# A change to a kernel

A Trainium2 kernel in Tile. Each change is traced through the code before it is run; then its result is given, and at the end why.

## The inputs

From the reference program:

~~~python
D_MODEL = 1024
BATCH = 1
SEQ = 256
DEPTH = 2
GRID_W = 64
CTX_LEN = 256
HEAD_DIM = 64
ROPE_BASE = 10000.0
Q_BLOCK = 128
NORM_EPS = 1e-6
LN_EPS = 1e-5
CONV_CH = D_MODEL // 2
CONV_WIDTH = 31
GQA_HEADS = (D_MODEL // 2) // HEAD_DIM
GQA_KV_HEADS = GQA_HEADS // 4
GQA_GROUP = GQA_HEADS // GQA_KV_HEADS
GQA_Q_W = GQA_HEADS * HEAD_DIM
GQA_KV_W = GQA_KV_HEADS * HEAD_DIM
EVEN_IN = 2 * CONV_CH + GQA_Q_W + 2 * GQA_KV_W
EVEN_MIX = CONV_CH + GQA_Q_W
DIFF_HEADS = D_MODEL // (2 * HEAD_DIM)
DIFF_V_DIM = 2 * HEAD_DIM
DIFF_QK_W = DIFF_HEADS * 2 * HEAD_DIM
ODD_IN = 3 * DIFF_QK_W
FFN_DIM = (7 * D_MODEL) // 2
N_EXPERTS = 8
TOP_K = 2
N_EVEN = (DEPTH + 1) // 2
N_ODD = DEPTH // 2
kernel_name = 'hybrid_conv_gqa_diffattn_moe_dit'
_drawn_inputs = setup_inputs
def setup_inputs(seed: int = 0) -> dict:
    key = jax.random.key(seed)
    ks = iter(jax.random.split(key, 32))
    f32 = jnp.float32
    D, F = D_MODEL, FFN_DIM
    def nrm(shape, scale):
        return jax.random.normal(next(ks), shape, f32) * scale
    def gain(shape):
        return 1.0 + nrm(shape, 0.02)
    return {
        'x': nrm((BATCH, SEQ, D), 1.0),
        'c': nrm((BATCH, D), 1.0),
        'ctx': nrm((BATCH, CTX_LEN, D), 1.0),
        'c_ctx': nrm((D,), 1.0),
        'ada_w': nrm((DEPTH, D, 6 * D), 0.5 * D ** -0.5),
        'ada_b': nrm((DEPTH, 6 * D), 0.02),
        'norm1_g': gain((DEPTH, D)),
        'norm2_g': gain((DEPTH, D)),
        'ev_w_in': nrm((N_EVEN, D, EVEN_IN), D ** -0.5),
        'ev_conv_w': nrm((N_EVEN, CONV_WIDTH, CONV_CH), CONV_WIDTH ** -0.5),
        'ev_ln_g': gain((N_EVEN, CONV_CH)),
        'ev_ln_b': nrm((N_EVEN, CONV_CH), 0.02),
        'ev_q_norm_g': gain((N_EVEN, HEAD_DIM)),
        'ev_k_norm_g': gain((N_EVEN, HEAD_DIM)),
        'ev_w_out': nrm((N_EVEN, EVEN_MIX, D), EVEN_MIX ** -0.5),
        'ev_ffn_wg': nrm((N_EVEN, D, F), D ** -0.5),
        'ev_ffn_wu': nrm((N_EVEN, D, F), D ** -0.5),
        'ev_ffn_wd': nrm((N_EVEN, F, D), F ** -0.5),
        'od_w_in': nrm((N_ODD, D, ODD_IN), D ** -0.5),
        'od_lam': nrm((N_ODD, 4, HEAD_DIM), 0.1),
        'od_subln_g': gain((N_ODD, DIFF_V_DIM)),
        'od_w_out': nrm((N_ODD, DIFF_HEADS * DIFF_V_DIM, D), (DIFF_HEADS * DIFF_V_DIM) ** -0.5),
        'od_router_w': nrm((N_ODD, D, N_EXPERTS), D ** -0.5),
        'od_moe_wg': nrm((N_ODD, N_EXPERTS, D, F), D ** -0.5),
        'od_moe_wu': nrm((N_ODD, N_EXPERTS, D, F), D ** -0.5),
        'od_moe_wd': nrm((N_ODD, N_EXPERTS, F, D), F ** -0.5),
        'final_norm_g': gain((D,)),
    }
def setup_inputs(seed=0):
    import zlib
    import numpy as np
    out = dict(_drawn_inputs(seed))
    spreads = {}
    factors = {'norm1_g': 5.401,
     'norm2_g': 3.923,
     'ev_ln_g': 8.0,
     'ev_ln_b': 8.0,
     'ev_q_norm_g': 8.0,
     'ev_k_norm_g': 8.0,
     'od_lam': 3.533,
     'od_subln_g': 8.0,
     'final_norm_g': 2.783}
    for name, (base, spread) in spreads.items():
        noise = np.random.default_rng([zlib.crc32(name.encode()), seed]).standard_normal(out[name].shape)
        drawn = base * np.exp(spread * noise) if base else spread * noise
        out[name] = __import__('jax').numpy.asarray(drawn.astype(out[name].dtype))
    for name, factor in factors.items():
        out[name] = (out[name] * factor).astype(out[name].dtype)
    return out
~~~

## The kernel

This version passes the check below. Parts that the changes do not touch are left out, as marked.

~~~python
import math
from contextlib import ExitStack
import numpy as np
import concourse.bass as bass
import concourse.tile as tile
from concourse import mybir
from concourse.masks import make_identity
F32 = mybir.dt.float32
F32R = mybir.dt.float32r
I32 = mybir.dt.int32
AF = mybir.ActivationFunctionType
OP = mybir.AluOpType
# ... lines 13 to 17 left out
class Stream:
    def __init__(self, nc, pool, source, order, raw):
# ... lines 20 to 23 left out
        self.tiles, self.left, self.parts = {}, {}, {}
        self.free = [(f"whi{i}", f"wlo{i}") for i in range(4)]
        self.home = set(self.free)
        self.slot = {}
# ... lines 28 to 31 left out
        if order is not None:
# ... lines 33 to 35 left out
            self.late = next((i for i, k in enumerate(self.dmas) if k[0] == "g"), 0) + 9
# ... lines 37 to 48 left out
    def once(self, pair, keep, far=True):
        if self.order is not None:
            t = tuple(pair)
            self.rawfree.append(t)
            if not keep:
                self.single.add(id(t))
                self.hold.append(t)
# ... lines 56 to 76 left out
        self.tiles[key] = t
        self.born[key] = self.ticks
        self.left[key] = 2
    def pump(self, n=10 ** 9):
        while self.rawfree and self.count < min(len(self.dmas), n):
            self.rawfree.sort(key=lambda t: id(t) in self.far)
            late = id(self.rawfree[0]) in self.far
            key = next(k for i, k in enumerate(self.dmas) if k not in self.born and (not late or i >= self.late))
            self.count += 1
            self.load(key)
    def used(self, key, n=1):
        self.left[key] -= n
        if self.left[key] == 0 and id(self.tiles[key]) not in self.single:
            self.rawfree.append(self.tiles[key])
        if self.order is not None:
            self.pump()
    def raw(self, key):
        self.log.append(("n", key))
        if self.order is None and key not in self.tiles:
# ... lines 96 to 101 left out
    def split(self, key, half):
# ... lines 103 to 105 left out
        if isinstance(t, tuple):
            n = len(t) // 2
            src = t[half * n:(half + 1) * n]
        else:
            src = [t[:, half * 1024:(half + 1) * 1024]]
# ... lines 111 to 114 left out
        for i, x in enumerate(src):
            self.nc.scalar.copy(hi[:, i * n:(i + 1) * n], x)
        self.parts[key, half] = (hi, lo)
        self.slot[key, half] = tags
        self.pending.append((key, src, hi, lo))
    def low(self):
        while self.pending:
            key, src, hi, lo = self.pending.pop(0)
            n = 1024 // len(src)
            for i, x in enumerate(src):
# ... lines 125 to 127 left out
    def step(self, n=1):
# ... lines 129 to 132 left out
        while n > 0 and self.free and self.next_split < len(self.splits):
            key, half = self.splits[self.next_split]
            if key not in self.tiles or self.ticks - self.born[key] < self.lag:
                return
            self.split(key, half)
            self.next_split += 1
            n -= 1
    def get(self, key, half):
        self.log.append(("s", key, half))
        if self.order is None:
            if key not in self.tiles:
                self.load(key)
            self.split(key, half)
            self.low()
        else:
            while (key, half) not in self.parts:
                k = self.splits[self.next_split]
                if k[0] not in self.tiles:
                    self.low()
                self.split(*k)
                self.next_split += 1
        if any(r[2] is self.parts[key, half][0] for r in self.pending):
            self.low()
        return self.parts[key, half]
    def done(self, key, *halves):
        for h in halves:
            self.parts.pop((key, h))
            tags = self.slot.pop((key, h))
            if tags in self.home:
                self.free.append(tags)
def build(nc, tc, a, out, order, dbg=None, stop=None):
    ctx = ExitStack()
    pool = ctx.enter_context(tc.tile_pool(name="sb", bufs=1))
    psum = ctx.enter_context(tc.tile_pool(name="ps", bufs=1, space=bass.MemoryType.PSUM))
# ... lines 167 to 169 left out
    PB = {"mm": 4, "tr": 2, "av": 1, "ad": 1}
# ... lines 171 to 176 left out
    def SM(n, name="sm", dt=F32):
        return pool.tile([128, n], dt, name=name, tag=f"sm{n}_{dt}", bufs={1: 16, 8: 18}.get(n, 12))
    dump = (lambda n, t: dbg(n, t)) if dbg else (lambda n, t: None)
    mm = nc.tensor.matmul
    def mm3(o, L, R, first, last):
        mm(o, L[0], R[0], start=first, stop=False)
        mm(o, L[0], R[1], start=False, stop=False)
        mm(o, L[1], R[0], start=False, stop=last)
# ... lines 185 to 188 left out
    BLOCKS = {"ada": 4, "adq": 8, "wout": 4, "fg": 8, "fu": 8, "fd": 2, "odin": 8, "g": 4, "u": 4, "d": 2}
# ... lines 190 to 202 left out
    ws = Stream(nc, pool, source, order, raws)
# ... lines 204 to 217 left out
    load_x(0)
    dq(rows[16:20], a["ev_ln_g"].rearrange("b (k p) -> (b k) p", p=128))
    dq(rows[20:24], a["ev_ln_b"].rearrange("b (k p) -> (b k) p", p=128))
    load_x(1)
    dq(prm[0:96], a["ada_b"].rearrange("l (k p) -> (l k) p", p=128))
    dq(prm[96:112], a["norm1_g"].rearrange("l (k p) -> (l k) p", p=128))
    dq(prm[112:128], a["norm2_g"].rearrange("l (k p) -> (l k) p", p=128))
    ws.start(2)
    load_x(2)
    load_x(3)
    ws.start()
    spare("p", "p", "p", "p", bufs=4, far=False)
    spare("pthi", "pthi", "ptlo", "ptlo", bufs=2, far=False)
    ropc = T([128, 2, 2, 64], "ropc")
    cwn = T([31, 512], "cwn", tag="b4")
    gq = T([128, 64], "gq")
    gk = T([128, 64], "gk")
    rw = T([128, 8, 8], "rw")
    def bc(t, src, n):
        nc.scalar.dma_start(t, bass.AP(tensor=src.tensor, offset=src.offset, ap=[[0, 128], [1, n]]))
    def late_inputs():
        nc.scalar.dma_start(cwn, a["ev_conv_w"][0])
        nc.scalar.dma_start(ropc, a["rope"])
        bc(gq, a["ev_q_norm_g"], 64)
        bc(gk, a["ev_k_norm_g"], 64)
        nc.scalar.dma_start(cst, a["cst"])
        nc.scalar.dma_start(rw, a["od_router_w"][0].rearrange("(k p) n -> p k n", p=128))
    U = cst[:, 0:128]
    iota = cst[:, 128:256]
    rev = cst[:, 256:264]
    iota8 = cst[:, 264:272]
    ident = T([128, 128], "ident")
    make_identity(nc, ident)
    nc.vector.memset(mhalf, -0.5)
    def tr(o, i):
        nc.tensor.transpose(o, i, ident[:i.shape[0], :i.shape[0]])
    p = PS("tr")
    tr(p[:, 0:24], rows)
    tr(p[:, 128:256], prm)
    prmT = T([128, 128], "prmT")
    s32 = T([128, 8, 32], "s32")
    nc.vector.memset(s32, 0.0)
    nc.scalar.activation(s32[:, :, 0:2].rearrange("p k s -> p s k"), p[:, 0:16].rearrange("p (s k) -> p s k", s=2), AF.Silu)
    nc.vector.tensor_copy(lnT, p[:, 16:24])
    nc.vector.tensor_copy(prmT, p[:, 128:256])
    mod = {}
    def ada_half(l, m, half, tag="ad", evac="ad"):
        if half == 0:
            mod[l, m] = T([128, 8, 2], f"mod{l}{m}")
        t = mod[l, m]
        ps = PS(tag)
        for kk in range(2):
            key = ("ada", l, m * 4 + half * 2 + kk)
            for i, x in enumerate(ws.raw(key)):
                mm(ps[32 * i:32 * i + 32], s32[:, kk * 4 + i, :], x, start=kk == 0, stop=kk == 1)
            ws.used(key, 2)
        yield
        row = W("row")
        nc.scalar.copy(row, ps)
        yield
        ps = PS(evac)
        for j in range(4):
            tr(ps[:, j * 128:(j + 1) * 128], row[:, j * 128:(j + 1) * 128])
        yield
        b0 = l * 48 + m * 8 + half * 4
        bias = prmT[:, b0:b0 + 4].unsqueeze(2).to_broadcast([128, 4, 2])
        o = t[:, half * 4:half * 4 + 4]
        nc.vector.tensor_reduce(o, ps.rearrange("p (j g s) -> p j s g", j=4, g=4)[:, :, 0:2], op=OP.add, axis=AX.X)
        nc.vector.tensor_tensor(o, o, bias, op=OP.add)
        yield
# ... lines 288 to 293 stand in the diff
                next(g)
            except StopIteration:
                return False
        return True
    def norm_cols(l, which):
        g = prmT[:, 96 + 16 * which + 8 * l:96 + 16 * which + 8 * l + 8].unsqueeze(2).to_broadcast([128, 8, 2])
        A = T([128, 8, 2], f"nA{l}{which}")
        nc.vector.scalar_tensor_tensor(A, mod[l, 1 + 3 * which], 1.0, g, op0=OP.add, op1=OP.mult)
        return A, mod[l, 3 * which]
    def gates(l, m, ns, g):
        for s in range(ns):
            for h in range(2):
                p = PS("tr")
                for j in range(4):
                    c = mod[l, m][:, h * 4 + j, s:s + 1]
                    mm(p[:, j * 128:(j + 1) * 128], c.to_broadcast([128, 128]), ident, start=True, stop=True)
                nc.scalar.copy(g[s][:, h * 512:(h + 1) * 512], p)
                yield
    def powm(src, n, scale, eps):
        v = SM(n, "v")
        nc.vector.tensor_scalar(v, src, scale, eps, op0=OP.mult, op1=OP.add)
        r = SM(n, "r")
        nc.gpsimd.tensor_tensor(r, v, mhalf[:, :n], op=OP.pow)
        return r
    def rms_rows(ts, xn):
        ss, rs = {}, {}
        n = len(ts)
        for i in range(n + 2):
            if i < n:
                ss[i] = SM(1, "ss")
                nc.scalar.activation(xn[i], X[ts[i]], AF.Square, accum_out=ss[i])
            if 1 <= i <= n:
                rs[i - 1] = powm(ss.pop(i - 1), 1, 1.0 / D, 1e-6)
            if i >= 2:
                nc.vector.tensor_scalar(xn[i - 2], X[ts[i - 2]], rs.pop(i - 2), None, op0=OP.mult)
            yield
    def xn_tiles(n):
        c = [T([128, 2, 1024], "xnA", tag="cA")] + ([T([128, 2, 1024], "xnB", tag="cB")] if n > 2 else [])
        return [c[i // 2][:, i % 2, :] for i in range(n)]
    def norm_T(xn, AB, hi, lo, dst=None, tags=("mm",), ks=range(8)):
        A, B = AB
        n = len(xn)
        prev = None
        for k in ks:
            p = PS(tags[k % len(tags)])
            for t in range(n):
                tr(p[:, t * 128:(t + 1) * 128], xn[t][:, k * 128:(k + 1) * 128])
            h = W("h", n * 128) if dst is None else dst[:, k]
            if n == 2 and k % 2:
                nc.vector.tensor_scalar(h, p[:, 0:256], A[:, k, 0:1], B[:, k, 0:1], op0=OP.mult, op1=OP.add)
            else:
                nc.scalar.activation(h[:, 0:256], p[:, 0:256], AF.Identity, scale=A[:, k, 0:1], bias=B[:, k, 0:1])
            if n > 2:
                nc.vector.tensor_scalar(h[:, 256:512], p[:, 256:512], A[:, k, 1:2], B[:, k, 1:2], op0=OP.mult,
                                        op1=OP.add)
            if hi is not None:
                if prev is not None:
                    parts(hi[:, k - 1, :], lo[:, k - 1, :], prev)
                prev = h
            yield
        if hi is not None:
            parts(hi[:, ks[-1], :], lo[:, ks[-1], :], prev)
    def norm_into(xn, AB, h, use, ks=range(8)):
        for i, _ in enumerate(norm_T(xn, AB, *h, tags=("tr", "tr", "av"), ks=ks)):
            ws.step()
            if i >= 2:
                use(ks[i - 2])
        use(ks[-2])
        use(ks[-1])
    def new_h(name):
        return (T([128, 8, 512], name + "hi", F32R, tag="hThi"), T([128, 8, 512], name + "lo", F32R, tag="hTlo"))
    xn = xn_tiles(4)
    run(rms_rows(range(2), xn[:2]))
    hT = new_h("hT")
    A = T([128, 8, 2], "nA00")
    B = T([128, 8, 2], "nB00")
# ... lines 370 to 372 left out
    def quarter(q):
        ps = PS("ad")
        for i in range(2):
            key = ("adq", 1 - i, q)
            blocks = ws.raw(key)
            for k in range(8):
                mm(ps[32 * (k % 4):32 * (k % 4) + 32, i * 256:i * 256 + 256], s32[:, k, :],
# ... lines 380 to 385 left out
        ps = PS("ad")
# ... lines 387 to 392 left out
        for i, o in enumerate((A, B)):
# ... lines 394 to 398 left out
    def ag_w(kind, jj):
        return [[t.rearrange("p (k n) -> p k n", k=4) for t in ws.get(("win", kind, jj), h)] for h in range(2)]
# ... lines 401 to 410 left out
    ba = [PS("mm") for _ in range(4)]
    una, ung = [[], []], [[], []]
    def use(k, which=(0, 1)):
        if k % 4 == 0:
            for i, u in enumerate((una, ung)):
                u[k // 4] = [t.rearrange("p (k n) -> p k n", k=4) for t in ws.get(("win", i, 0), k // 4)]
# ... lines 417 to 474 left out
    def conv_p():
# ... lines 476 to 491 left out
        for i, (j, w) in enumerate(todo):
# ... lines 493 to 524 left out
    def ag1():
        for i in (1, 0):
            u = ag_w(i, 1)
            for j in (2, 3):
                o = PS("ad")
# ... lines 530 to 541 left out
    half = lambda ap, h: ap.rearrange("... (x h i) -> ... x h i", x=2, h=2)[..., h, :]
    nc.gpsimd.tensor_scalar(gq, gq, 0.125, None, op0=OP.mult)
    for i, g in enumerate((gq, gk)):
# ... lines 545 to 565 left out
    un = [[t.rearrange("p (k n) -> p k n", k=4) for t in ws.get(("win", 3, 0), h)] for h in range(2)]
# ... lines 567 to 645 left out
    bq = [PS("av"), PS("mm"), PS("mm"), PS("mm")]
    un = [[t.rearrange("p (k n) -> p k n", k=2) for t in ws.get(("win", 2, i // 2), i % 2)] for i in range(4)]
# ... lines 648 to 693 left out
    fillers = [ada(0, 2), ada(0, 4), ada(0, 3)]
    def fill(n):
        while n > 0 and fillers:
            if run(fillers[0], 1):
                n -= 1
            else:
                fillers.pop(0)
# ... lines 701 to 710 left out
    def ev_A(i):
# ... lines 712 to 714 left out
        st[i] = sc = PS("mm")[:, :nk]
# ... lines 716 to 738 left out
    def ev_D(i):
# ... lines 740 to 742 left out
        if h % 4 == 0:
            st["av"] = PS("av")
        o = st["av"][:, h % 4 * 128:h % 4 * 128 + 128].rearrange("p (g d) -> p g d", g=2)
        for b in range(nb):
            mm3(o, [x[:, b, :] for x in hl], [vv[q][:, 4 - nb + b] for q in range(2)], b == 0, b == nb - 1)
    def ev_E(t, g):
        r = SM(4, "rc")
        nc.vector.reciprocal(r, st["sum", t][:, g * 4:g * 4 + 4])
        on = W("on", 256)
        nc.vector.tensor_tensor(heads(on), st["av"].rearrange("p (h g d) -> p h g d", h=4, g=2)[:, :, g],
                                r.unsqueeze(2).to_broadcast([128, 4, 64]), op=OP.mult)
        yield
        p = PS("mm")[:, 0:256]
# ... lines 756 to 774 left out
        r = powm(mv[:, :, 1], 4, 1.0, 1e-5)
        yield
        for t in range(4):
            nc.vector.tensor_scalar(yn[0][:, t], yn[0][:, t], mv[:, t, 0:1], r[:, t:t + 1], op0=OP.subtract,
                                    op1=OP.mult)
    def conv_silu():
        for j in range(4):
            p = PS("tr")
            for t in range(4):
                tr(p[:, t * 128:(t + 1) * 128], yn[0][:, t, j * 128:(j + 1) * 128])
            cs = W("cs")
            nc.scalar.activation(cs, p, AF.Silu, scale=lnT[:, j:j + 1], bias=lnT[:, 4 + j:5 + j])
            parts(cat[0][:, j, :], cat[1][:, j, :], cs)
            yield
    ws.lag = 5
    lng = conv_ln()
    n = len(units)
    evs = None
    for i in range(n + 8):
        if 0 < i < 7:
            run(ag2, 1)
        if i < n:
            ev_A(i)
        if 3 <= i < n + 3:
            ev_C(i - 3)
        if 2 <= i < n + 2:
            ev_exp(i - 2)
        if evs is not None:
            run(evs, 1)
        if 1 <= i < n + 1:
            ev_max(i - 1)
        if 4 <= i < n + 4:
            ev_parts(i - 4)
        if 5 <= i < n + 5:
            ev_D(i - 5)
            if i % 4 == 0:
                evs = ev_E((i - 5) // 8, (i - 5) // 4 % 2)
        run(qlast, 1)
        ws.step()
        rest = conv(2, 1 + i % 2)
        if i < 6:
            run(ag2, 1)
        if i == 9:
            run(ag2)
            cat[:] = new_h("cat")
        if i >= 9:
            fill(2 if i >= 16 and i % 3 == 0 else 1)
        if i >= 34:
            conv_rest()
            rest = False
        if not rest:
            run(lng, 1 + i % 2)
    dump("ypad", ypad)
    dump("qT", qT[0][0].bitcast(F32))
    dump("kT", kT[0].bitcast(F32))
    dump("cathi", cat[0].bitcast(F32))
    conv_rest()
    run(lng)
    fill(10 ** 6)
    ws.lag = 0
    sil = conv_silu()
    def residual(t, c0, c1, ps, g, eng=None):
        tmp = pool.tile([128, 512], F32, name="tmp", tag="p", bufs=4)
        nc.vector.tensor_tensor(tmp, ps, g[t // 2][:, c0:c1], op=OP.mult)
        (eng or nc.gpsimd).tensor_tensor(X[t][:, c0:c1], X[t][:, c0:c1], tmp, op=OP.add)
    extra = [("b4", "b6")]
    ws.more(extra)
    for t in range(4):
        X[t] = T([128, 1024], f"x{t}")
# ... lines 844 to 850 stand in the diff
    def w_out(half_, kk, t, bank, un, first, last):
        for kt in range(2):
            k = kk * 2 + kt
            mm3(bank, [x[:, k, t * 128:(t + 1) * 128] for x in cat], [x[:, kt, :] for x in un],
                first and kt == 0, last and kt == 1)
    def w_out_w(half_, kk):
        return [t.rearrange("p (k n) -> p k n", k=2) for t in ws.get(("wout", 0, half_, kk // 2), kk % 2)]
    bo = [PS("mm") for _ in range(4)]
    for i, kk in enumerate((2, 3, 0, 1)):
        un = w_out_w(0, kk)
        for t in range(4):
            w_out(0, kk, t, bo[t], un, i == 0, i == 3)
        ws.done(("wout", 0, 0, kk // 2), kk % 2)
        ws.step()
# ... lines 865 to 876 stand in the diff
            w_out(1, kk, t, bank, uns[kk], i == 0, i == 3)
            if t == 3:
                ws.done(("wout", 0, 1, kk // 2), kk % 2)
# ... lines 880 to 885 stand in the diff
        dump(f"x1_{t}", X[t])
    if stop == "mix0":
# ... lines 888 to 904 stand in the diff
        b = {}
        hi = lo = None
        if c < 14:
            hi = pool.tile([128, 2, 512], F32R, name="hidhi", tag=f"b{c % 2}", bufs=1)
            lo = pool.tile([128, 2, 512], F32R, name="hidlo", tag=f"b{2 + c % 2}", bufs=1)
            hid[c] = (hi, lo)
            sg = {}
            for kind in ("fg", "fu"):
                lead = c == 0 and kind == "fg"
                if not lead:
                    un = [[t.rearrange("p (k n) -> p k n", k=4) for t in ws.get((kind, c), h)] for h in range(2)]
                for j in range(2):
                    p = first[j] if lead else PS("mm")
                    for k in range(0 if lead else 8):
                        mm3(p, [t[:, k % 4, j * 128:(j + 1) * 128] for t in un[k // 4]],
                            [t[:, k, :] for t in h2], k == 0, k == 7)
                    if j == 1:
                        ws.done((kind, c), 0, 1)
                    if kind == "fg":
                        sg[j] = pool.tile([128, 512], F32, name="silu", tag=("pthi", "ptlo")[j], bufs=2)
                        nc.scalar.activation(sg[j], p, AF.Silu)
                    else:
                        nc.vector.tensor_tensor(sg[j], p, sg[j], op=OP.mult)
                        parts(hi[:, j, :], lo[:, j, :], sg[j])
                    if c == 0:
                        run(gg, 1)
                    elif j == 0:
                        fill(1)
                    ws.step(1 + j)
        if c >= 1:
            hl = hid.pop(c - 1)
            un = [ws.get(("fd", c - 1), h) for h in range(2)]
            i = 0
            for t in range(4):
                for o in range(2):
                    p = PS(("tr", "tr", "av")[i % 3])
                    for f in range(2):
                        mm3(p, [x[:, f, t * 128:(t + 1) * 128] for x in hl],
                            [x[:, o * 512:(o + 1) * 512] for x in un[f]], f == 0, f == 1)
                    residual(t, o * 512, o * 512 + 512, p, g, nc.vector if c == 14 else None)
                    i += 1
                    if i in (2, 4):
                        ws.step()
                    if i == 6 or i == 3 and c % 3 == 0:
# ... lines 949 to 954 stand in the diff
        if c == 13:
            ws.fewer(extra)
        if c == 14:
# ... lines 958 to 964 stand in the diff
        ctx.close()
# ... lines 966 to 973 stand in the diff
    ropq = T([128, 2, 2, 64], "ropq", tag="CSG")
    nc.gpsimd.tensor_scalar(ropq, ropc, 0.125, None, op0=OP.mult)
    gl = T([128, 128], "gl")
    def lam():
        lamb = W("lamb", 256)
        bc(lamb, a["od_lam"], 256)
        bc(gl, a["od_subln_g"], 128)
        yield
        lt = W("lt", 128)
        lr = SM(2, "lr")
        for i in range(2):
            nc.vector.tensor_tensor(lt[:, 64 * i:64 * i + 64], lamb[:, 128 * i:128 * i + 64],
                                    lamb[:, 128 * i + 64:128 * i + 128], op=OP.mult)
        nc.vector.tensor_reduce(lr, lt.rearrange("p (i n) -> p i n", i=2), op=OP.add, axis=AX.X)
        le = SM(2, "le")
        nc.scalar.activation(le, lr, AF.Exp)
        nc.vector.tensor_tensor(nlam, le[:, 1:2], le[:, 0:1], op=OP.subtract)
        nc.vector.tensor_scalar(nlam, nlam, -LAM_INIT, None, op0=OP.add)
        nc.vector.tensor_scalar(gl, gl, 1.0 - LAM_INIT, None, op0=OP.mult)
        yield
    clock, plan = [0], {}
    def at(t, fn, frees=False):
        plan.setdefault(t, []).append((not frees, fn))
    def beat():
        for _, fn in sorted(plan.pop(clock[0], []), key=lambda e: e[0]):
            fn()
        clock[0] += 1
    q1 = lambda g: [qall[:, g % 2, i] for i in range(2)]
    k1, v1 = {}, {}
    nturn = [0]
    def rotate(g, w, t0, src, t):
        r = turned[:, nturn[0] % 2]
        nturn[0] += 1
        def first():
            if t0 == 0:
                rop = (ropq, ropc)[w]
                tmp = W("rt")
                for i in range(2):
                    sl = slice(i * 256, i * 256 + 256)
                    rope(r[:, sl], src(i), rop[:, 0, i], rop[:, 1, i], 4, tmp[:, sl])
            else:
                nc.scalar.copy(r, src(None))
        hold = []
        def turn():
            p = PS("tr")
            hold.append(p)
            for h in range(2):
                for i in range(2):
                    tr(p[:, h * 256 + i * 128:h * 256 + i * 128 + 128], r[:, i * 256 + h * 128:i * 256 + h * 128 + 128])
        def last():
            pv = hold[0].rearrange("p (h n) -> p h n", h=2)
            if w == 0:
                parts(*[x.rearrange("p (h n) -> p h n", h=2) for x in q1(g)], pv)
            else:
                parts(*[x[:, :, t0 * 128:t0 * 128 + 256] for x in k1[g]], pv)
        d = 1 if t0 else 2
        at(t, first, True)
        at(t + d, turn)
        at(t + d + 1, last, True)
    def k_tiles(g):
        k1[g] = [T([128, 2, 512], f"k1{i}", F32R, tag=f"b{(g % 2) * 2 + i}") for i in range(2)]
    def v_tiles(g):
        v1[g] = [T([128, 4, 256], f"v1{i}", F32R, tag=f"b{4 + (g % 2) * 2 + i}") for i in range(2)]
    def proj_w(g, w):
        return [[t.rearrange("p (k n) -> p k n", k=4) for t in ws.get(("odin", w, g), h)] for h in range(2)]
    def proj_mm(o, un, t, k):
        mm3(o, [x[:, k, t * 128:(t + 1) * 128] for x in h3], [x[:, k % 4, :] for x in un[k // 4]], k == 0, k == 7)
    def proj1(g, skip=False):
        for w, nt in ((0, 2), (1, 4), (2, 4)):
# ... lines 1043 to 1046 left out
            for t in range(2 if lead else 0, nt):
                if t % 2 == 0:
                    b = PS("mm")
# ... lines 1050 to 1068 left out
    def od_A(J):
        g, h, t = units1[J]
        st1[J] = []
        for c in range(2):
            rs = slice(c * 64, c * 64 + 64)
            sc = PS("mm")
            mm3(sc, [x[rs, h * 256 + t * 128:h * 256 + t * 128 + 128] for x in q1(g)], [x[rs, h, :] for x in k1[g]],
                True, True)
            st1[J].append(sc)
    def od_exp(J):
        nm = [row_max(sc) for sc in st1[J]]
        st1[J] = [row_exp(sc, m) for sc, m in zip(st1[J], nm)]
    def od_B(J):
        (p0, m0), (p1, m1) = st1[J]
        r = SM(2, "r01")
        nc.vector.reciprocal(r[:, 0:1], m0)
        nc.vector.reciprocal(r[:, 1:2], m1)
        nc.vector.tensor_tensor(r[:, 1:2], r[:, 1:2], nlam, op=OP.mult)
        nc.gpsimd.tensor_scalar(p0, p0, r[:, 0:1], 0.0, op0=OP.mult, op1=OP.add)
        st1[J] = (p0, p1, r)
    def od_B2(J):
        p0, p1, r = st1[J]
        nc.vector.scalar_tensor_tensor(p0, p1, r[:, 1:2], p0, op0=OP.mult, op1=OP.add)
        st1[J] = p0
    def od_C(J):
        p = PS("tr")
        for b in range(4):
            tr(p[:, b * 128:(b + 1) * 128], st1[J][:, b * 128:(b + 1) * 128])
        st1[J] = p
    def od_parts(J):
        hl = [pool.tile([128, 512], F32R, name="pt", tag=n, bufs=2) for n in ("pthi", "ptlo")]
        parts(*hl, st1[J])
        st1[J] = hl
    ob = {}
    def od_D(J):
        g, h, t = units1[J]
        hl = st1.pop(J)
        if J % 4 == 0:
            ob[0] = PS("av")
        o = ob[0][:, (J % 4) * 128:(J % 4) * 128 + 128]
        for b in range(4):
            mm3(o, [x[:, b * 128:(b + 1) * 128] for x in hl], [x[:, b, h * 128:(h + 1) * 128] for x in v1[g]],
                b == 0, b == 3)
    def od_norm(g):
        sq = W("osq")
        nc.scalar.activation(sq, ob[0], AF.Square)
        ss = SM(4, "oss")
        nc.vector.tensor_reduce(ss, sq.rearrange("p (j n) -> p j n", j=4), op=OP.add, axis=AX.X)
        ob["r"] = powm(ss, 4, 1.0 / 128, 1e-6)
    def od_gain(g):
        ob["on"] = on = W("on")
        for j in range(4):
            nc.vector.scalar_tensor_tensor(on[:, j * 128:(j + 1) * 128], ob[0][:, j * 128:(j + 1) * 128],
                                           ob["r"][:, j:j + 1], gl, op0=OP.mult, op1=OP.mult)
    def od_turn(g):
        ob["t"] = p = PS("tr")
        for j in range(4):
            _, h, t = units1[j]
            tr(p[:, h * 256 + t * 128:h * 256 + t * 128 + 128], ob["on"][:, j * 128:(j + 1) * 128])
    def od_out(g):
        h0 = g * 2
        parts(och[h0 // 4][:, h0 % 4:h0 % 4 + 2, :], ocl[:, h0:h0 + 2, :], ob["t"].rearrange("p (h n) -> p h n", h=2))
    def plan_att(g, t0, offs):
        for j in range(4):
            J, s = 4 * g + j, t0 + offs[j]
            for d, f in enumerate((od_A, od_exp, od_B, od_B2, od_C, od_parts, od_D)):
                at(s + d, lambda f=f, J=J: f(J), f in (od_exp, od_parts))
        for d, f in enumerate((od_norm, od_gain, od_turn, od_out)):
            at(s + 7 + d, lambda f=f, g=g: f(g), f in (od_gain, od_out))
    unq, unk = proj_w(0, 0), proj_w(0, 1)
    bank = [PS("mm") for _ in range(4)]
    def use(k):
# ... lines 1141 to 1146 stand in the diff
    ocl = T([128, 8, 256], "ocl", F32R, tag="cB")
    och = [T([128, 4, 256], f"och{i}", F32R, tag=f"x{2 + i}") for i in range(2)]
    k_tiles(0)
    rotate(0, 0, 0, lambda i: bank[i][:, 0:256], 0)
    rotate(0, 1, 0, lambda i: bank[2 + i][:, 0:256], 1)
    lm = lam()
    for g in range(4):
        plan_att(g, 10 * g + 5, (0, 2, 5, 7) if g < 3 else (0, 2, 4, 6))
    for g in range(4):
        pg = proj1(g, g == 0)
        while run(pg, 1):
            beat()
            if 1 <= clock[0] <= 3:
                run(lm, 1)
            if clock[0] % 2:
                fill(1)
    rawx = T([128, 2, 2048], "rawx", tag="hTlo")
    nc.gpsimd.memset(rawx[:, 0, 0:1], 0.0)
    ws.more_raw([rawx[:, i] for i in range(2)])
    gate = [T([128, 1024], "gate2b", tag="b0")]
    gg = gates(1, 2, 1, gate)
    bo = {}
    def w_out1(half_, i, ts, un=None):
        un = un or w_out1_w(half_, i)
        for t in ts:
            for kt in range(2):
                k = i * 2 + kt
                mm3(bo[half_, t], [och[k // 4][:, k % 4, t * 128:(t + 1) * 128], ocl[:, k, t * 128:(t + 1) * 128]],
                    [x[:, kt, :] for x in un], k == 0, k == 7)
    def w_out1_w(half_, i):
        return [t.rearrange("p (k n) -> p k n", k=2) for t in ws.get(("wout", 1, half_, i // 2), i % 2)]
    def w_done(half_, i):
        ws.done(("wout", 1, half_, i // 2), i % 2)
# ... lines 1180 to 1185 stand in the diff
        if clock[0] == 40:
            spare("b4", "b5")
        if clock[0] == 43:
            spare("b1", "b3")
        if clock[0] == 49:
            until = spare("b6", "s4", keep=True)
            for t in range(2):
                bo[1, t] = PS("mm")
        if clock[0] in (43, 45):
            run(gg, 1)
        if clock[0] in (42, 44, 46):
            w_out1(0, clock[0] // 2 - 21, range(2))
            w_done(0, clock[0] // 2 - 21)
        if clock[0] in (49, 50, 51):
            w_out1(1, clock[0] - 49, range(2))
            w_done(1, clock[0] - 49)
    run(gg)
    spare("pthi", "pthi", "ptlo", "ptlo", bufs=2, keep=True)
    for i in range(2):
        dump(f"och{i}", och[i].bitcast(F32))
    g = gate
    w_out1(0, 3, range(2))
    w_done(0, 3)
    xn = xn_tiles(2)
    rr = rms_rows(range(2), xn)
    un = w_out1_w(1, 3)
    for t in range(2):
        w_out1(1, 3, (t,), un)
        residual(t, 0, 512, bo[0, t], g)
    w_done(1, 3)
    for t in range(2):
        residual(t, 512, 1024, bo[1, t], g, nc.vector)
        run(rr, 1)
    for t in range(2):
        dump(f"x3_{t}", X[t])
    if stop == "mix1":
        ctx.close()
        return ws
    AB = norm_cols(1, 1)
    run(rr)
    fill(10 ** 6)
# ... lines 1227 to 1233 stand in the diff
        pass
    for t in range(2):
# ... lines 1236 to 1242 stand in the diff
    L = lg[:, 0:16].rearrange("p (t e) -> p t e", t=2)
    ones = T([128, 128], "ones")
    nc.vector.memset(ones, 1.0)
    revb = rev.unsqueeze(1).to_broadcast([128, 2, 8])
    def best(src, n):
        v = T([128, 2], f"v{n}")
        nc.vector.tensor_reduce(v, src, op=OP.max, axis=AX.X)
        e = T([128, 2, 8], f"eq{n}")
        nc.vector.tensor_tensor(e, src, v.unsqueeze(2).to_broadcast([128, 2, 8]), op=OP.is_equal)
        nc.vector.tensor_tensor(e, e, revb, op=OP.mult)
        m = T([128, 2], f"mr{n}")
        nc.vector.tensor_reduce(m, e, op=OP.max, axis=AX.X)
        nc.vector.tensor_tensor(e, revb, m.unsqueeze(2).to_broadcast([128, 2, 8]), op=OP.is_equal)
        return v, e
    v1, o1 = best(L, 1)
    L2 = T([128, 2, 8], "L2")
    nc.vector.scalar_tensor_tensor(L2, o1, -3.0e38, L, op0=OP.mult, op1=OP.add)
    v2, o2 = best(L2, 2)
    mask = T([128, 2, 8], "mask")
    nc.vector.tensor_tensor(mask, o1, o2, op=OP.add)
    for t in range(2):
        nc.gpsimd.tensor_tensor(nhl[:, 1, t], xn[t], nhl[:, 0, t].bitcast(F32), op=OP.subtract)
    pp = PS("av")
    mm(pp[:, 0:16], U, mask.rearrange("p t e -> p (t e)"), start=True, stop=False)
    mm(pp[:, 8:16], ones, mask[:, 0], start=False, stop=True)
    pos = T([128, 2, 8], "pos")
    nc.vector.tensor_copy(pos, pp[:, 0:16].rearrange("p (t e) -> p t e", t=2))
    ya = [T([128, 1024], f"ya{t}", tag=f"x{2 + t}") for t in range(2)]
    hF, place = {}, []
    def hidden(i):
        if i == 0 or i == len(steps) - 1:
            place.append(T([128, 2, 512], "hF", F32R, tag="b0" if i else "b7"))
        return place[-1]
    def one_hot(poscol, maskcol, tag):
        S = T([128, 2, 128], "S", F32R, tag=tag)
        for t in range(2):
            nc.vector.tensor_scalar(S[:, t], iota, poscol(t), maskcol(t), op0=OP.is_equal, op1=OP.mult)
        return S
    def back(S, PT):
        p = PS("tr")
        for t in range(2):
            tr(p[:, t * 128:(t + 1) * 128], S[:, t].bitcast(F32))
        nc.vector.tensor_copy(PT, p[:, 0:256])
    def rows_of(S, q, hh):
        p = PS("tr")
        for k in range(4):
            o = p[:, k * 128:(k + 1) * 128]
            sl = slice((q * 4 + k) * 128, (q * 4 + k) * 128 + 128)
            for i, x in enumerate((nhl[:, 0], nhl[:, 1])):
                for t in range(2):
                    mm(o, x[:, t, sl], S[:, t], start=i == 0 and t == 0, stop=i == 1 and t == 1)
        for k in range(4):
            kk = q * 4 + k
            nc.scalar.activation(hh[:, k], p[:, k * 128:(k + 1) * 128], AF.Identity, scale=AB[0][:, kk, 0:1],
                                 bias=AB[1][:, kk, 0:1])
    xg, PTs = {}, {}
    HOME = [("b0", "b2"), ("b1", "b3"), ("b4", "b5")]
    def slots_of(e):
        return [T([128, 8, 128], n, F32R, tag=HOME[e % 3][i]) for i, n in enumerate(("xghi", "xglo"))]
    def turned_back(e, S):
        PTs[e] = T([128, 256], "PT", F32R, tag=("ropc", "s32")[e % 2])
        back(S, PTs[e])
        yield
    def gather(e):
        S = one_hot(lambda t: pos[:, t, e:e + 1], lambda t: mask[:, t, e:e + 1], "CSG")
        hi, lo = slots_of(e)
        yield
        for q in range(2):
            hh = W("hg").rearrange("p (k n) -> p k n", k=4)
# ... lines 1312 to 1318 left out
    def gather2(e):
# ... lines 1320 to 1326 left out
        for q in range(4):
            p = PS("tr")
            for i in range(2):
                k = 2 * q + i
                for n, x in enumerate((nhl[:, 0], nhl[:, 1])):
                    for t in range(2):
                        mm(p[:, i * 256:i * 256 + 256], x[:, t, k * 128:k * 128 + 128], S[:, t].rearrange("p j n -> p (j n)"),
# ... lines 1334 to 1349 left out
    def moe_up(i, between):
        e, c = steps[i]
        b = []
        for kind in ("g", "u"):
            p = PS("mm")
            b.append(p)
            for q in range(4):
                un = [t.rearrange("p (k n) -> p k n", k=2) for t in ws.get((kind, e, c, q // 2), q % 2)]
# ... lines 1358 to 1362 left out
            if kind == "g":
                between()
# ... lines 1365 to 1376 left out
    def moe_down(i, fs=range(4)):
        e, c = steps[i]
        if c == 0 and 0 in fs:
            acc[e] = (PS("av"), PS("ad"))
        h = hF[i]
        for f in fs:
            un = ws.get(("d", e, c, f // 2), f % 2)
# ... lines 1384 to 1396 left out
    def combine(hl, PT, col, first):
        for t in range(2):
            for o in range(2):
                p = PS("tr")
                for q in range(2):
                    mm(p, PT[:, t * 128:(t + 1) * 128], hl[q][:, o * 512:(o + 1) * 512], start=q == 0, stop=q == 1)
# ... lines 1403 to 1409 left out
    def base():
        fgain.append(T([128, 1024], "fgain", tag="s4"))
# ... lines 1412 to 1419 left out
    def add_to_x(hl, PT, col):
        for t in range(2):
            for o in range(2):
                p = PS("tr")
                for q in range(2):
                    mm(p, PT[:, t * 128:(t + 1) * 128], hl[q][:, o * 512:(o + 1) * 512], start=q == 0, stop=q == 1)
# ... lines 1426 to 1455 left out
    def count():
        pp = PS("tr")
        for t in range(2):
            mm(pp[:, 0:8], ones, mask[:, t], start=t == 0, stop=t == 1)
# ... lines 1460 to 1463 left out
    jobs = [a15[1], a15[0], first, count()]
# ... lines 1465 to 1469 left out
    for i in range(n):
        e, c = steps[i]
        if c == 1 and e > 0:
            jobs.append(combine(outp.pop(e - 1), PTs.pop(e - 1), lambda t, e=e: comb[:, t, e - 1:e], e == 1))
        if c == 3 and e == 0:
            jobs.append(gather(1))
        if c == 3 and e % 2 and e + 1 < NE:
            jobs.append(gather2(e + 1))
        if c == 3 and e + 1 in later:
            jobs.append(turned_back(e + 1, later.pop(e + 1)))
        if c == 0 and e == NE - 1:
            ws.retire(until)
        if c == 3 and e == NE - 1:
            jobs.append(base())
# ... lines 1484 to 1495 left out
    un = [ws.get(("d", e, 6, 1), f) for f in range(2)]
# ... lines 1497 to 1499 left out
    halves = [slice(o * 512, o * 512 + 512) for o in range(2)]
    for o in range(2):
        for f in range(2):
            mm3(acc[e][o], [h[:, q, (2 + f) * 128:(3 + f) * 128] for q in range(2)], [x[:, halves[o]] for x in un[f]],
                False, f == 1)
    def gated_out(o):
        og.append(W("og"))
        nc.vector.tensor_tensor(og[o], acc[e][o], gate5[0][:, halves[o]], op=OP.mult)
        ohl.append(T([128, 2, 512], "ogp", F32R, tag=f"b{1 + 2 * o}"))
# ... lines 1509 to 1511 left out
    def onto(o, t):
        p = PS(("tr", "mm")[o])
        for q in range(2):
            mm(p, PT[:, t * 128:(t + 1) * 128], ohl[o][:, q], start=q == 0, stop=q == 1)
        x = X[t][:, halves[o]]
        nc.vector.scalar_tensor_tensor(x, p, comb[:, t, e:e + 1], x, op0=OP.mult, op1=OP.add)
        nc.scalar.activation(ya[t][:, halves[o]], x, AF.Square, accum_out=fss[:, t, o:o + 1])
# ... lines 1519 to 1526 left out
    def final(ss):
        rs = []
        for t in range(2):
            v = SM(1, "fv")
            nc.vector.tensor_tensor(v, ss[:, t, 0:1], ss[:, t, 1:2], op=OP.add)
            rs.append(powm(v, 1, 1.0 / D, 1e-6))
        for t in range(2):
            for o in range(2):
                y = ya[t][:, halves[o]]
                nc.vector.scalar_tensor_tensor(y, X[t][:, halves[o]], rs[t], fgain[0][:, halves[o]], op0=OP.mult, op1=OP.mult)
                (nc.sync, nc.scalar)[o].dma_start(out[0, t * 128:(t + 1) * 128, halves[o]], y)
# ... lines 1538 to 1541 left out
    with tc.If(cnt > 128):
        with tc.For_i(0, NE, 1) as ei:
# ... lines 1544 to 1559 left out
            ac = (PS("av"), PS("ad"))
# ... lines 1561 to 1570 left out
            for c in range(7):
                b = []
                for nm in ("t_g", "t_u"):
                    p = PS("mm")
                    b.append(p)
                    for q in range(2):
                        w = rawt(nm, c, q)
                        for k in range(4):
                            mm(p, hh[:, q * 4 + k], w[:, k, :], start=q == 0 and k == 0, stop=q == 1 and k == 3)
# ... lines 1580 to 1587 left out
                for q in range(2):
                    w = rawt("t_d", c, q)
                    for f in range(2):
                        ff = q * 2 + f
                        for o in range(2):
                            mm(ac[o], hf[:, ff * 128:(ff + 1) * 128], w[:, f, o * 512:(o + 1) * 512],
# ... lines 1594 to 1615 left out
def weights(v):
    ada, win, odin = v["ada_w"], v["ev_w_in"][0], v["od_w_in"][0]
    out = {}
    t = blocks(ada, 512, 512)
    out["t_ada"] = t.transpose(0, 2, 1, 3, 4).reshape(2, 24, 128, 2048)
    out["t_adq"] = blocks(ada[0, :, :2048], 1024, 256).reshape(2, 4, 128, 2048)
# ... lines 1622 to 1656 left out
        ws = build(nc, tc, aps, out, order, (lambda n, t: dbg(nc, n, t)) if dbg else None, stop)
# ... lines 1658 to 1667 left out
~~~

## The check

Each version is built for the chip and then run in the instruction-level simulator with its race detector on. The run must end, and the outputs must be finite and agree with the reference within bounds. A version can fail by a data race, a semaphore race, a deadlock, NaN or inf, wrong values, a read of memory that it has not written, or a refusal by the build. The simulator fills memory that was never written with NaN and refuses most reads of bytes that still belong to an earlier tile. Tile gives a tile its slot at its first write; tiles of one tag take their slots in the order in which the code first writes them, while other ready work may be reordered; a deadlock over slots is found when the kernel is built. The race detector takes semaphore waits and drains, with what follows from them, as order. Queue order serves between TensorE's matmuls and transposes, except in the row-tile case below; on another engine it does not order a compute instruction's write after an earlier compute instruction's read, whatever the distance. It also counts as data races, when nothing orders them, two engines on one PSUM bank and 32-partition quadrant, reads included; two matmuls from different row tiles of one tiling mode into one bank and quadrant; and two Pool instructions in which different Q7 cores both read or both write the same 16 partitions, the cores being counted from each operand's start partition. A wait on an engine's compute instruction covers its earlier compute instructions. Most reads of SBUF or PSUM bytes last written under another tensor's name are refused, padding included.

## Change 1, to the kernel above

~~~diff
--- before.py
+++ after.py
@@ -288,6 +288,10 @@
     def ada(l, m):
         for half in range(2):
             yield from ada_half(l, m, half)
+    def ahead(l, m, half, tag):
+        g = ada_half(l, m, half, tag)
+        run(g, 1)
+        fillers.append(g)
     def run(g, n=10 ** 9):
         for _ in range(n):
             try:
@@ -844,7 +848,6 @@
         load_x(t)
     g = [T([128, 1024], f"gate2{i}", tag=f"b{i}") for i in range(2)]
     gg = gates(0, 2, 2, g)
-    fillers += [ada_half(0, 5, 0)]
     run(sil, 1)
     xn = xn_tiles(4)
     rr = rms_rows(range(4), xn)
@@ -865,12 +868,9 @@
         run(sil, 2)
         if i >= 1:
             run(gg, 2)
-        fill(2)
     for t in range(4):
         residual(t, 0, 512, bo[t], g)
-    fill(10 ** 6)
     uns = {kk: w_out_w(1, kk) for kk in (2, 3, 0, 1)}
-    fillers += [ada_half(0, 5, 1)]
     for t in range(4):
         bank = PS("mm")
         for i, kk in enumerate((2, 3, 0, 1)):
@@ -880,6 +880,9 @@
                 ws.step()
         residual(t, 512, 1024, bank, g, nc.vector)
         run(rr, 1)
+    un0 = [[t.rearrange("p (k n) -> p k n", k=4) for t in ws.get(("fg", 0), h)] for h in range(2)]
+    for l, m, half, tag in ((0, 5, 0, "ad"), (0, 5, 1, "mm"), (1, 1, 0, "mm")):
+        ahead(l, m, half, tag)
     run(rr)
     dump("cat", cat[0].bitcast(F32))
     for t in range(4):
@@ -888,17 +891,17 @@
         ctx.close()
         return ws
     AB = norm_cols(0, 1)
-    fill(10 ** 6)
     h2 = new_h("h2")
     first = [PS("mm") for _ in range(2)]
-    un0 = [[t.rearrange("p (k n) -> p k n", k=4) for t in ws.get(("fg", 0), h)] for h in range(2)]
     def use(k):
         for j in range(2):
             mm3(first[j], [t[:, k % 4, j * 128:(j + 1) * 128] for t in un0[k // 4]], [t[:, k, :] for t in h2],
                 k == 0, k == 7)
+        if k >= 2:
+            fill(1)
     norm_into(xn, AB, h2, use)
     g = [T([128, 1024], f"gate5{i}", tag=f"b{5 + 2 * i}") for i in range(2)]
-    fillers += [ada(1, m) for m in (1, 0, 2)]
+    fillers += [ada_half(1, 1, 1), ada(1, 0)]
     gg = gates(0, 5, 2, g)
     hid = {}
     def ffn_chunk(c):
@@ -949,6 +952,9 @@
                         fill(1)
                 if c == 14:
                     run(rr, 1)
+                    if t == 1:
+                        fill(10 ** 6)
+                        ahead(1, 2, 0, "ad")
             ws.done(("fd", c - 1), 0, 1)
             ws.step(2)
     for c in range(15):
@@ -958,7 +964,8 @@
             xn = xn_tiles(4)
             rr = rms_rows(range(4), xn)
         ffn_chunk(c)
-    fill(10 ** 6)
+    ahead(1, 2, 1, "mm")
+    ahead(1, 4, 0, "mm")
     for t in range(4):
         dump(f"x2_{t}", X[t])
     if stop == "ffn0":
@@ -966,8 +973,7 @@
         return ws
     run(rr)
     AB = norm_cols(1, 0)
-    fillers += [ada(1, m) for m in (4, 3)]
-    fill(2)
+    fillers += [ada_half(1, 4, 1)]
     h3 = new_h("h3")
     turned = T([128, 2, 512], "turned", tag="s4")
     nlam = T([128, 1], "nlam")
@@ -1141,6 +1147,8 @@
         for i in range(2):
             proj_mm(bank[i][:, 0:256], unq, i, k)
             proj_mm(bank[2 + i][:, 0:256], unk, i, k)
+        if k >= 2:
+            fill(1)
     norm_into(xn, AB, h3, use)
     ws.done(("odin", 0, 0), 0, 1)
     qall = T([128, 2, 2, 512], "qall", F32R, tag="cA")
@@ -1180,6 +1188,7 @@
         ws.step()
     for t in range(2):
         bo[0, t] = PS("mm")
+    fillers += [ada(1, 3)]
     while plan:
         beat()
         fill(1)
@@ -1227,7 +1236,8 @@
     spare("x2", "x3")
     spare("p", "p", "p", "p", bufs=4, keep=True)
     a15 = [ada_half(1, 5, i, "mm", "tr") for i in range(2)]
-    run(a15[0], 1)
+    for x in a15:
+        run(x, 1)
     lg = PS("av")
     ht = T([128, 8, 256], "ht", tag="cB")
     for _ in norm_T(xn, AB, None, None, ht):
@@ -1236,7 +1246,6 @@
         for k in range(8):
             mm(lg[:, t * 8:t * 8 + 8], ht[:, k, t * 128:(t + 1) * 128], rw[:, k, :], start=k == 0, stop=k == 7)
     run(a15[0], 1)
-    run(a15[1], 1)
     nhl = T([128, 2, 2, 1024], "nhl", F32R, tag="hThi")
     for t in range(2):
         nc.scalar.copy(nhl[:, 0, t], xn[t])
~~~

### Trace

1. The hunks, in order:
- `ahead` is new: it builds `ada_half(l, m, half, tag)`, runs its first stage and appends it to `fillers`. It touches PSUM tag `ad` or `mm`.
- `ada_half(0,5,0)` and `(0,5,1)` leave the w_out part, with `fill(2)` and `fill(10**6)`.
- `un0` moves up, then come `ahead` for (0,5,0) on `ad`, and (0,5,1) and (1,1,0) on `mm`.
- `fill(10**6)` before `h2` goes, and `use` gets `fill(1)` for `k >= 2`. The FFN fillers become `ada_half(1,1,1)` and `ada(1,0)`.
- In chunk 14 at `t == 1`: drain, then `ahead(1,2,0,"ad")`. After the chunks: (1,2,1) and (1,4,0) on `mm`, then filler (1,4,1).
- The layer 1 `use` gets the same fill. `ada(1,3)` is appended before `while plan`.
- Both `a15` generators run their first stage before the router norm.

2. Names. `ahead` closes over `run` and `fillers`, both of which exist before its first call. `ada_half` makes `mod[l, m]` only when `half == 0`. The orders are (0,5,0) then (0,5,1), (1,1,0) then (1,1,1), (1,2,0) then (1,2,1), (1,4,0) then (1,4,1), and `a15[0]` then `a15[1]`. Every half 1 finds its tile.

3. Does layer 0 fill `mod[0,5]` before `gates(0, 5, 2, g)` reads it? `fill(10 ** 6)` before `conv_silu` emptied the list. After the first yield a half has three more: row copy, transposes, reduce with bias. `norm_into` calls `use` for k = 0 to 7, so there are six fills. k=2,3,4 finish (0,5,0). At k=5 the `StopIteration` costs no count and the row of (0,5,1) is copied, then come transposes and reduce at k=6,7. Both halves are written before chunk 0 starts `gg`.

4. PSUM in layer 0. `PB` gives `mm` 4, `tr` 2, `av` 1, `ad` 1. Held are `ad` by (0,5,0), two `mm` by (0,5,1) and (1,1,0), and two `mm` by `first`: exactly 4. The evacuation `PS("ad")` follows the row copy that frees the earlier `ad` bank. In chunk 0 the `fu` banks get the slots freed by (0,5,1) and `first`, while (1,1,0) keeps one until the chunk 1 fill. Three slots stay in use for the FFN, so it proceeds.

5. FFN fillers. The remaining stages are 3 for (1,1,0), 4 for (1,1,1) and 8 for `ada(1,0)`. Each of chunks 1 to 13 fills at j=0 of both kinds, and at i=6, so 15 are soon spent; the drain in chunk 14 makes it certain. `norm_cols(1, 0)` reads `mod[1,1]` and returns `mod[1,0]`, both complete.

6. Stage 1 of (1,2,0) follows that drain, so `ad` has no older holder. At t=2, i=6, `fill(1)` copies its row. After the chunks, (1,2,1) and (1,4,0) take two `mm` banks. Then `bank = [PS("mm") for _ in range(4)]` asks for four more, six in all against 4 slots. Is there a cycle?

7. At k=0 `bank[0]` and `bank[2]` take the two free slots, and `bank[1]` and `bank[3]` must wait for the `mm` banks of (1,2,1) and (1,4,0). The six fills are: k=2 transposes of (1,2,0), k=3 its reduce, k=4 row of (1,2,1), k=5 transposes, k=6 reduce, k=7 row of (1,4,0). The freeing reads are later in the code than the blocked matmuls. What does each need? `nc.scalar.copy(row, ps)` needs the finished bank and a slot for `row`. If `row` shares slots with `h`, the row of (1,2,1) comes after h0 to h6 and that of (1,4,0) after h0 to h7. Each `h` needs transposes into `tr` or `av`, and is released by `parts` into `h3`; none of these reads `bank`. A row slot is freed by transposes into `ad`, freed in turn by a reduce into `mod`. None reads `bank` either.

8. The first-write order within tag `mm` is still (1,2,1), (1,4,0), then the banks, and the copies write no `mm` tile. As ready work may be reordered around a waiting matmul, both copies can run and the banks receive their slots. There is an inversion in code order but no dependence cycle. The lines defining `W` and `parts` are left out, so the number of row slots cannot be read; the chain is free of `bank` whichever tag they use.

9. Do weight slots join the loop? `unq` and `unk` hold four split pairs, and `ws.fewer(extra)` ran at chunk 13. The six fills reach no `ws.raw`, since (1,4,1) has not started. No raw or split slot stands between the copies and `bank`.

10. Later consumers. `mod[1,2]` is complete at k=6, and `gates(1, 2, 1, gate)` runs at clocks 43 and 45. (1,4,0) has two stages left and (1,4,1) four, spent on odd clocks during `proj1`. `ada(1,3)` needs eight; its loop runs a fill per beat to the last planned job: 35 + 6 + 7 + 3 = 51, from clock 36 (the loop tests for 40). `norm_cols(1, 1)` needs `mod[1,4]` written and `mod[1,3]` created, and both hold. The `fill(10 ** 6)` after it closes `mod[1,3]` before `norm_T` reads it.

11. The stream order. `dmas` and `splits` come from the logged sequence, which follows the changed code. `un0` asks for `("fg", 0)` after all four `wout` halves were given back at t=3, so free pairs exist, and fg0 was the next split anyway. Each ada key gets `ws.used(key, 2)` right after its matmuls. The inside of `raw` is partly left out; no printed line makes a key be asked for before its place.

12. `a15`: two `mm` banks are held, and `norm_T` with its default tag `mm` turns over the other two. The row of `a15[0]` frees one afterwards, `a15[1]` is the first job, and evacuation stays on `tr`.

13. PSUM sharing. The Trainium skill's PSUM page says `first_mm` clears one bank on the quadrants written. Here each column tile starts its own quadrant at kk=0 in a bank held by one tile, so no other group's bits are cleared. Whole-bank release separates the engines.

14. The riskiest access is the first write of `bank[1]` and `bank[3]` with two `mm` banks still unread. `nc.scalar.copy(row, ps)`, which depends on no bank matmul, closes it. No mod column is read before its reduce. The forecast is a pass, with slot deadlock at that place as the remaining doubt.

Verdict before the run: it passes the check (chance of passing: 77 in 100).

### Result

The version deadlocked.

~~~text
DeadlockException: Deadlock detected!
Tile mm_6058 (needed by I-6095, InstMatmult from kernel.py::182) is waiting for a slot of tag 'mm' (without tag= or offset=, a tile's tag is its name) of pool 'ps' (bufs=4); all of that tag's slots are held by mm_6001, mm_6013, mm_6057, mm_6059.
If the tiles on a line above must be live at the same time, raise bufs= for their tag or give some of them another tag.
  line 1673, in kernel: _, order = make(arrays, None)
  line 1665, in make: with tile.TileContext(nc) as tc:
~~~

## Trying a fix

The layer 1 projection asks tag mm for six banks with bufs=4. mm_6001 and mm_6013 fit the first stages of (1,2,1) and (1,4,0). mm_6057 to mm_6060 fit bank[0] to bank[3]; use(0) writes bank[0], then bank[2], so mm_6058 is bank[1], which I-6095 in mm3 needs. Step 7 saw this overlap, but step 8 relied on reordering. The two ahead calls after the chunks set it off: their freeing row copies come only at k=4 and k=7, behind the blocked matmul. They were not brought forward, likely because the row slots follow the h tiles. Both copies must stand before bank. Eight stages after the filler list do that: two for (1,2,0), three each for (1,2,1) and (1,4,0). Completing (1,4,0) also leaves no row waiting across the norm.

~~~diff
--- before.py
+++ after.py
@@ -975,4 +975,5 @@
     AB = norm_cols(1, 0)
     fillers += [ada_half(1, 4, 1)]
+    fill(8)
     h3 = new_h("h3")
     turned = T([128, 2, 512], "turned", tag="s4")
~~~

Both mm copies now precede the four bank writes, so all four slots can be released, and the early first matmuls and the fills in use remain. The new risk is that (1,4,1) starts at k=2: it reaches ws.raw inside the norm while four split pairs are held, and the raw slots there cannot be fully counted. Its ad bank and single row repeat the layer 0 pattern. A later fault around ada(1,3) may also have been hidden. Chance of passing: 77 in 100.

The patched version passed the check.

The run confirms that no slot deadlock remains and that later code passes; the patched version was not run on a chip. It cures the fault. Of the eight stages it brings forward, six would have run in `use` and the last two, those that finish (1,4,0), after the norm; now the four stages of (1,4,1) run in `use` instead. The first six stages already put both copies before `bank`; the other two are not needed for that. "Both copies must stand before bank" is too strong: banks outside `mm` might serve. The row-slot link was a guess at left-out lines. No run tested the other hunks alone.

## Why change 1 failed

The deciding rule, from the code's order and the message, is that a slot was wanted before its holders' readers had been written, and the scheduler did not get past that. The four accumulators could not give way either, since each stays open until k == 7.

Before the change, `fill(10 ** 6)` after the chunks emptied the list, and the `fill(2)` that followed ran the first two stages of a half, its matmuls and its row copy, on the default tag `ad`. Nothing suspended held an `mm` bank when `bank` was allocated.

On a chip. The build stops while the instructions are being ordered, so no program exists and nothing reaches a chip.

The trace in hindsight. Steps 6 and 7 found the place, the six banks, and the readers later in code than the blocked matmul. Step 8 went wrong: "both copies can run and the banks receive their slots". It assumed that the scheduler would bring the copies forward whatever slots they queue behind. Step 8 itself admitted that the number of row slots "cannot be read", then declared the chain free whichever tag they use. What kept the copies back is not shown by the message or the printed lines. Step 14 repeats that closure.

The traceback stops in `make(arrays, None)`, the build that makes the log, so the logged order of step 11 was not yet in use. That does not alter the `mm` count. The later steps on `ada(1,3)` and `a15` were not reached by the failing version; the patched version ran that code unchanged and passed.

To carry over. When a generator is suspended between writing a PSUM tile and reading it, add its held banks to the tiles of that tag that are first written before the resuming call and whose last use is not also written before it. If the sum exceeds `bufs`, do not count on reordering to run the freeing read early.
